# A change to a kernel

A Trainium2 kernel in Tile. Each change is traced through the code before it is run; then its result is given, and at the end why.

## The inputs

From the reference program:

~~~python
D_MODEL = 1024
BATCH = 1
SEQ = 512
DEPTH = 2
SSM_GROUPS = 32
SSM_GROUP_CH = 16
SSM_WIDTH = SSM_GROUPS * SSM_GROUP_CH
SSM_STATE = 64
DT_MIN = 1e-3
DT_MAX = 1e-1
ATTN_HEADS = 4
ATTN_HEAD_DIM = 64
ATTN_V_DIM = 2 * ATTN_HEAD_DIM
QK_WIDTH = ATTN_HEADS * 2 * ATTN_HEAD_DIM
ATTN_WIDTH = ATTN_HEADS * ATTN_V_DIM
Q_BLOCK = 128
NEG_BIG = -1e30
IN_SIZES = (SSM_WIDTH, QK_WIDTH, QK_WIDTH, ATTN_WIDTH, D_MODEL, D_MODEL)
IN_WIDTH = sum(IN_SIZES)
IN_SPLITS = [int(s) for s in np.cumsum(IN_SIZES)[:-1]]
PEER_HEADS = 8
PEER_N_KEYS = 128
PEER_N_EXPERTS = PEER_N_KEYS * PEER_N_KEYS
PEER_KEY_DIM = 256
PEER_HALF = PEER_KEY_DIM // 2
PEER_TOPK = 16
PEER_TOKEN_BLOCK = 128
RMS_EPS = 1e-6
kernel_name = 'hybrid_s5_diffattn_peer_adaln'
~~~

The reference program's inputs, by name, type and shape:

~~~text
x: float32 [1, 512, 1024]
c: float32 [1, 1024]
ada_w: float32 [2, 1024, 6144]
ada_b: float32 [2, 6144]
norm1_w: float32 [2, 1024]
norm2_w: float32 [2, 1024]
w_in: float32 [2, 1024, 4096]
ssm_log_dt: float32 [2, 32]
ssm_a_re: float32 [2, 32, 64]
ssm_a_im: float32 [2, 32, 64]
ssm_b_re: float32 [2, 32, 64, 16]
ssm_b_im: float32 [2, 32, 64, 16]
ssm_c_re: float32 [2, 32, 16, 64]
ssm_c_im: float32 [2, 32, 16, 64]
ssm_d: float32 [2, 32, 16]
ssm_glu_w: float32 [2, 512, 2048]
q_norm_w: float32 [2, 64]
k_norm_w: float32 [2, 64]
lambda_q1: float32 [2, 64]
lambda_k1: float32 [2, 64]
lambda_q2: float32 [2, 64]
lambda_k2: float32 [2, 64]
subln_w: float32 [2, 128]
attn_up_w: float32 [2, 512, 1024]
w_out: float32 [2, 1024, 1024]
peer_wq: float32 [2, 1024, 2048]
peer_k1: float32 [2, 128, 128]
peer_k2: float32 [2, 128, 128]
peer_u: float32 [2, 16384, 1024]
peer_v: float32 [2, 16384, 1024]
~~~

## The kernel

This version passes the check below. Parts that the changes do not touch are left out, as marked.

~~~python
import math
from contextlib import ExitStack, contextmanager
import concourse.bass as bass
import concourse.tile as tile
from concourse import mybir
from concourse._compat import with_exitstack
from concourse.masks import make_identity
F32 = mybir.dt.float32
F32R = mybir.dt.float32r
BF16 = mybir.dt.bfloat16
I32 = mybir.dt.int32
U32 = mybir.dt.uint32
# ... lines 13 to 15 left out
DEPTH = 2
D = 1024
SEQ = 512
NK = 128
NEXP = NK * NK
HEADS = 4
PH = 8
TOPK = 16
EPS = 1e-6
NEG = -3.4028235e38
RND = 12582912.0
TABW = 1024 + 512 + 128
DENSE = (1, 2, 3)
# ... lines 29 to 40 stand in the diff
def run(stream):
    for _ in stream:
        pass
@with_exitstack
def trunk(ctx, tc, x, c, ada_w, ada_b, n1, n2, w_in, log_dt, a_re, a_im, b_re, b_im, c_re, c_im, dsk,
          glu_w, qn, kn, lam, subln, up_w, w_out, wq, pk, u_tab, v_tab, u_t, out):
    nc = tc.nc
    V, S, G, T = nc.vector, nc.scalar, nc.gpsimd, nc.tensor
    ctx.enter_context(nc.allow_non_contiguous_dma(reason="small layout loads"))
    const = ctx.enter_context(tc.tile_pool(name="const", bufs=1))
    dram = ctx.enter_context(tc.tile_pool(name="dram", bufs=1, space=bass.MemoryType.DRAM))
    keep = ctx.enter_context(tc.tile_pool(name="keep", bufs=1))
    wp = ctx.enter_context(tc.tile_pool(name="wp", bufs=4))
    sgp = ctx.enter_context(tc.tile_pool(name="sgp", bufs=3))
    sm = ctx.enter_context(tc.tile_pool(name="sm", bufs=3))
    @contextmanager
    def phase(name, sb, psum):
        with ExitStack() as st:
            yield [st.enter_context(tc.tile_pool(name=name + n, bufs=b)) for n, b in sb] + [
                st.enter_context(tc.tile_pool(name=name + n, bufs=b, space=bass.MemoryType.PSUM)) for n, b in psum]
# ... lines 61 to 66 left out
    ones = const.tile([128, 128], F32, name="ones")
    V.memset(ones, 1.0)
    iota128 = const.tile([128, 128], F32, name="iota128")
    G.iota(iota128, pattern=[[1, 128]], base=0, channel_multiplier=0, allow_small_or_imprecise_dtypes=True)
# ... lines 71 to 73 left out
    G.affine_select(out=causal, in_=causal, pattern=[[-1, 128]], compare_op=ALU.is_ge, fill=-1e30, base=0,
                    channel_multiplier=1)
    xm = [dram.tile([SEQ, D], F32, name=f"xm{l}") for l in range(DEPTH)]
# ... lines 77 to 80 left out
    wd = [dram.tile([8 * NT, 128, 128, 16], F32, name=f"wd{l}") for l in range(DEPTH)]
# ... lines 82 to 84 left out
    csil = const.tile([128, 8], F32, name="csil")
    S.activation(csil, ccol, AF.Tanh, scale=0.5)
    V.tensor_scalar(csil, csil, 0.5, 0.5, op0=ALU.mult, op1=ALU.add)
    V.tensor_tensor(csil, csil, ccol, op=ALU.mult)
    mags, carries, dcols, lams, pks, cols = [], [], [], [], [], []
    def layer_consts(l):
# ... lines 91 to 102 left out
        nc.scalar.dma_start(lt, lam[l:l + 1].to_broadcast([128, 4, 64]))
        V.tensor_tensor(lt[:, 0:2], lt[:, 0:2], lt[:, 2:4], op=ALU.mult)
        l2 = sm.tile([128, 2], F32, name="l2")
        V.reduce_sum(l2, lt[:, 0:2], axis=AX.X)
        S.activation(l2, l2, AF.Exp)
        nl = keep.tile([128, 1], F32, name=f"nlam{l}")
        V.tensor_tensor(nl, l2[:, 1:2], l2[:, 0:1], op=ALU.subtract)
        V.tensor_scalar(nl, nl, linit, None, op0=ALU.subtract)
        lams.append(nl)
# ... lines 112 to 118 stand in the diff
            return sm.tile([128, 16], F32, name=f"t16_{cnt[0]}", bufs=1)
        def tt(o, a, b, op):
            V.tensor_tensor(o, a, b, op=op)
        lr, li, dt = t16(), t16(), t16()
# ... lines 123 to 125 left out
        G.tensor_tensor(dt, ebase, dt, op=ALU.pow)
        mag = keep.tile([128, 16], F32, name=f"mag{l}")
        tt(mag, lr, dt, ALU.mult)
        G.tensor_tensor(mag, ebase, mag, op=ALU.pow)
# ... lines 130 to 136 left out
        V.tensor_scalar(n, n, RND, None, op0=ALU.subtract)
        c1, c2 = 6.28125, 1.9350051879882812e-3
        c3 = 2 * math.pi - c1 - c2
        for cc in (c1, c2, c3):
            V.scalar_tensor_tensor(th, n, -cc, th, op0=ALU.mult, op1=ALU.add)
        hv, z, sn, cs = n, t16(), t16(), t16()
        V.tensor_scalar(hv, th, 0.5, None, op0=ALU.mult)
# ... lines 144 to 150 left out
        V.scalar_tensor_tensor(sn, sn, 1.0, hv, op0=ALU.add, op1=ALU.mult)
        poly(cs, [-1.0 / f(14), 1.0 / f(12), -1.0 / f(10), 1.0 / f(8), -1.0 / f(6), 1.0 / f(4), -1.0 / f(2)])
        ct, st_ = t16(), t16()
        V.scalar_tensor_tensor(st_, cs, 1.0, sn, op0=ALU.add, op1=ALU.mult)
        V.tensor_scalar(st_, st_, 2.0, None, op0=ALU.mult)
# ... lines 156 to 160 left out
        V.tensor_scalar(nr, nr, 1.0, None, op0=ALU.subtract)
# ... lines 162 to 168 left out
        tt(fr, fr, t1, ALU.add)
# ... lines 170 to 172 left out
        tt(fi, fi, t1, ALU.subtract)
        tt(fi, fi, den, ALU.mult)
        def b16(a):
            return a.unsqueeze(2).to_broadcast([128, 16, 16])
        bri = tp.tile([128, 2, 16, 16], F32, name="bri", tag="zq")
# ... lines 178 to 184 stand in the diff
        tt(bb[:, 1], bri[:, 1], b16(fr), ALU.mult)
        tt(t2, bri[:, 0], b16(fi), ALU.mult)
# ... lines 187 to 193 stand in the diff
                    V.tensor_copy(blk[64 * h:64 * h + 64, :, j, 32 * j + 16 * h:32 * j + 16 * h + 16],
                                  bb[64 * h:64 * h + 64, k].rearrange("p (s j) h -> p s j h", j=4)[:, :, j])
            for q in range(4):
                tr = ptr()
                for j in range(4):
                    T.transpose(tr[:, 128 * j:128 * j + 128], blk[:, q, j], ident)
                bo = tp.tile([128, 2, 256], F32, name="bo", tag="wT")
                S.copy(bo, tr.rearrange("p (a n) -> p a n", a=2))
                nc.sync.dma_start(tabd[l][2 * q:2 * q + 2, :, 1024 + 256 * k:1280 + 256 * k].rearrange("a p n -> p a n"),
                                  bo)
                yield
# ... lines 205 to 211 stand in the diff
            V.tensor_copy(ctv[sl, :, :, 0, 16 * h:16 * h + 16], cri[sl, 0].rearrange("p (a s) h -> p a s h", s=2))
            V.tensor_scalar(ctv[sl, :, :, 1, 16 * h:16 * h + 16], cri[sl, 1].rearrange("p (a s) h -> p a s h", s=2),
                            -1.0, None, op0=ALU.mult)
        nc.sync.dma_start(tabd[l][:, :, 1536:].rearrange("a p n -> p a n"),
# ... lines 216 to 223 stand in the diff
            w = 1
            while w < 256:
                lr_ = er[:, :, w - 1:w].to_broadcast([128, 2, w])
                li_ = ei[:, :, w - 1:w].to_broadcast([128, 2, w])
                tt(er[:, :, w:2 * w], er[:, :, 0:w], lr_, ALU.mult)
                tt(tmp[:, :, 0:w], ei[:, :, 0:w], li_, ALU.mult)
                tt(er[:, :, w:2 * w], er[:, :, w:2 * w], tmp[:, :, 0:w], ALU.subtract)
                tt(ei[:, :, w:2 * w], ei[:, :, 0:w], lr_, ALU.mult)
                tt(tmp[:, :, 0:w], er[:, :, 0:w], li_, ALU.mult)
                tt(ei[:, :, w:2 * w], ei[:, :, w:2 * w], tmp[:, :, 0:w], ALU.add)
                w *= 2
            nc.sync.dma_start(tabd[l][a, :, 0:1024], e.rearrange("p c s n -> p (c s n)"))
            yield
    def load_w(src, col, rows):
        res = []
        for k in range(rows // 512):
            t = wp.tile([128, 4, 512], F32, name="wt")
# ... lines 241 to 260 stand in the diff
            if j // 2 in (1, 4):
                b = sgp.tile([128, 512], F32, name="sg")[0:1]
                nc.scalar.dma_start(b, (n1 if j < 6 else n2)[l:l + 1, 512 * (j % 2):512 * (j % 2) + 512])
                V.scalar_tensor_tensor(r, r, 1.0, b, op0=ALU.add, op1=ALU.mult)
            nc.scalar.dma_start(md[l][j // 2:j // 2 + 1, 512 * (j % 2):512 * (j % 2) + 512], r)
            yield
    def row(l, j, t):
        nc.scalar.dma_start(t, md[l][j:j + 1].to_broadcast([128, D]))
        return t
    def rstd_of(ss, n, width):
        r = sm.tile([128, 16], F32, name="rstd")
# ... lines 272 to 278 stand in the diff
        uT = fp.tile([128, 4, SEQ], F32, name="uT")
        yT = fp.tile([128, 4, SEQ], F32, name="yT")
        attT = fp.tile([128, HEADS, SEQ], F32, name="attT")
# ... lines 282 to 288 stand in the diff
            return trp.tile([128, 512], F32, name="tr")
        def but():
            return bup.tile([128, 512], F32, name="bu")
        def sgt():
            return sgp.tile([128, 512], F32, name="sg")
# ... lines 294 to 296 left out
        def tok(i):
            return slice(128 * i, 128 * i + 128)
        def to_T(src, i, put):
            for k in range(0, 8, 4):
                tr = trt()
# ... lines 302 to 304 left out
        def put_mod(o):
            def put(k, i, tr):
                for j in range(4):
# ... lines 308 to 310 left out
                    else:
                        S.activation(hT[:, k + j, tok(i)], tr[:, j], AF.Identity, bias=sh, scale=s1)
            return put
        def put_copy(k, i, tr):
            S.copy(hT[:, k:k + 4, tok(i)], tr)
        def normed(xt, xn):
            ss = sm.tile([128, 1], F32, name="ss")
            S.activation(xn, xt, AF.Square, accum_out=ss)
            r = rstd_of(ss, D, 1)
            V.tensor_scalar(xn, xt, r, None, op0=ALU.mult)
# ... lines 321 to 328 stand in the diff
                yield
        def zmm(w, act, i, nk):
            p = mmt()
            for k in range(nk):
                T.matmul(p, act[:, k, tok(i)], w[k], start=(k == 0), stop=(k == nk - 1))
            return p
        def z_u():
            w = load_w(w_in[l], 0, D)
# ... lines 337 to 342 left out
        def ssm(hf):
            mag, cr = mags[l], carries[l]
            hs = slice(256 * hf, 256 * hf + 256)
            for q in range(4):
                xs, tabs = [], []
                for a in (2 * q, 2 * q + 1):
                    tab = tp.tile([128, 2048], F32, name="tab")
                    nc.sync.dma_start(tab[:, 0:TABW], tabd[l][a])
                    tabs.append(tab)
                    er, ei = tab[:, 0:512], tab[:, 512:1024]
                    bbv = tab[:, 1024:1536].rearrange("p (k s n) -> p k s n", k=2, s=2)
                    bu = []
                    for k in range(2):
                        p = but()
                        for s in range(2):
# ... lines 358 to 365 stand in the diff
                    V.tensor_tensor(wt[:, 1], bu[0], ei, op=ALU.mult)
                    G.tensor_tensor(vt[:, 0], vt[:, 0], wt[:, 0], op=ALU.add)
                    G.tensor_tensor(vt[:, 1], vt[:, 1], wt[:, 1], op=ALU.subtract)
                    for k in range(2):
                        for s in range(2):
                            st = 2 * a + s
                            V.tensor_tensor_scan(yt[:, k, 256 * s:256 * s + 256],
                                                 mag[:, st:st + 1].to_broadcast([128, 256]),
# ... lines 374 to 386 left out
                for b in range(2):
                    ctv = tabs[b][:, 1536:1664].rearrange("p (s k n) -> p s k n", s=2, k=2)
# ... lines 389 to 393 left out
                yy = tp.tile([128, 256], F32, name="yy")
# ... lines 395 to 397 left out
        def qkv():
            for which in (2, 3, 1):
                w = load_w(w_in[l], 512 * which, D)
                for i in range(4):
                    p = zmm(w, hT, i, 8)
                    if which == 3:
                        S.copy(vv[:, i], p)
                        yield
                        continue
                    dst, cidx = ((kT, 1), (qT, 0))[which == 1]
                    zq = tp.tile([128, 512], F32, name="zq")
                    S.activation(zq, p, AF.Square)
                    ss8 = sm.tile([128, 8], F32, name="ss8")
                    V.reduce_sum(ss8, zq.rearrange("p (g n) -> p g n", g=8), axis=AX.X)
                    r = rstd_of(ss8, 64, 8)
                    V.tensor_tensor(zq.rearrange("p (g n) -> p g n", g=8), p.rearrange("p (g n) -> p g n", g=8),
                                    r.unsqueeze(2).to_broadcast([128, 8, 64]), op=ALU.mult)
                    tr = trt()
                    for h in range(HEADS):
                        T.transpose(tr[:, 128 * h:128 * h + 128], zq[:, 128 * h:128 * h + 128], ident)
                    S.mul(dst[:, :, tok(i)], tr.rearrange("p (h n) -> p h n", h=HEADS), cols[l][:, cidx:cidx + 1])
                    yield
        def attention(i):
            nk = 128 * (i + 1)
            ops = atp.tile([128, 512], F32, name="at")
            for h in range(HEADS):
                sc = scp.tile([128, 2, 512], F32, name="sc")
                for k in range(2):
                    T.matmul(sc[:, k, :nk], qT[64 * k:64 * k + 64, h, tok(i)], kT[64 * k:64 * k + 64, h, :nk],
                             start=True, stop=True)
                V.tensor_tensor(sc[:, :, nk - 128:nk], sc[:, :, nk - 128:nk],
                                causal.unsqueeze(1).to_broadcast([128, 2, 128]), op=ALU.add)
                nm = sm.tile([128, 2], F32, name="nm")
                V.tensor_reduce(nm, sc[:, :, :nk], axis=AX.X, op=ALU.max, negate=True)
                pe = tp.tile([128, 2, 512], F32, name="pe", bufs=1)
                sums = sm.tile([128, 2], F32, name="sums")
                for k in range(2):
                    S.activation(pe[:, k, :nk], sc[:, k, :nk], AF.Exp, bias=nm[:, k:k + 1],
                                 accum_out=sums[:, k:k + 1])
                rc = sm.tile([128, 2], F32, name="rc")
                V.reciprocal(rc, sums)
                V.tensor_tensor(rc[:, 1:2], rc[:, 1:2], lams[l], op=ALU.mult)
                S.mul(pe[:, 1, :nk], pe[:, 1, :nk], rc[:, 1:2])
                V.scalar_tensor_tensor(pe[:, 0, :nk], pe[:, 0, :nk], rc[:, 0:1], pe[:, 1, :nk], op0=ALU.mult,
                                       op1=ALU.add)
                tr = trt()
                for b in range(i + 1):
                    T.transpose(tr[:, 128 * b:128 * b + 128], pe[:, 0, 128 * b:128 * b + 128], ident)
                wT = tp.tile([128, 512], F32, name="wT")
                S.copy(wT[:, :nk], tr[:, :nk])
                for b in range(i + 1):
                    T.matmul(ops[:, 128 * h:128 * h + 128], wT[:, 128 * b:128 * b + 128],
                             vv[:, b, 128 * h:128 * h + 128], start=(b == 0), stop=(b == i))
                yield
            oo = tp.tile([128, 512], F32, name="zq")
            S.activation(oo, ops, AF.Square)
            ss4 = sm.tile([128, 4], F32, name="ss4")
            V.reduce_sum(ss4, oo.rearrange("p (g n) -> p g n", g=4), axis=AX.X)
            r = rstd_of(ss4, 128, 4)
            V.tensor_tensor(oo.rearrange("p (g n) -> p g n", g=4), ops.rearrange("p (g n) -> p g n", g=4),
                            r.unsqueeze(2).to_broadcast([128, 4, 128]), op=ALU.mult)
            tr = trt()
            for h in range(HEADS):
                T.transpose(tr[:, 128 * h:128 * h + 128], oo[:, 128 * h:128 * h + 128], ident)
            S.mul(attT[:, :, tok(i)], tr.rearrange("p (h n) -> p h n", h=HEADS), cols[l][:, 2:3])
            yield
        def gate_s(tiles, mg):
            for n in range(2):
                w = load_w(w_in[l], 2048 + 512 * n, D)
                for i in tiles:
                    if n == 0:
                        mg[i] = b4()
                    S.activation(mg[i][:, 512 * n:512 * n + 512], zmm(w, hT, i, 8), AF.Sigmoid)
                    yield
        def branches(tiles, mg):
            for n in range(2):
                sl = slice(512 * n, 512 * n + 512)
                wv = load_w(glu_w[l], 512 * n, 512)
                wg = load_w(glu_w[l], 1024 + 512 * n, 512)
                for i in tiles:
                    pg = zmm(wg, yT, i, 4)
                    sg = sgt()
                    S.activation(sg, pg, AF.Sigmoid)
                    G.tensor_tensor(sg, sg, mg[i][:, sl], op=ALU.mult)
                    pv = zmm(wv, yT, i, 4)
                    V.tensor_tensor(mg[i][:, sl], pv, sg, op=ALU.mult)
                    yield
            for n in range(2):
                sl = slice(512 * n, 512 * n + 512)
                wa = load_w(w_in[l], 3072 + 512 * n, D)
                wu = load_w(up_w[l], 512 * n, 512)
                for i in tiles:
                    pg = zmm(wa, hT, i, 8)
                    sg = sgt()
                    S.activation(sg, pg, AF.Sigmoid)
                    pu = zmm(wu, attT, i, 4)
                    V.tensor_tensor(sg, pu, sg, op=ALU.mult)
                    G.tensor_tensor(mg[i][:, sl], mg[i][:, sl], sg, op=ALU.add)
                    yield
        def project(tiles, mg):
            for i in tiles:
                to_T(mg[i], i, put_copy)
            g1 = row(l, 2, b4())
            ws = [load_w(w_out[l], 512 * n, D) for n in range(2)]
            for i in tiles:
                xt = b4()
                nc.sync.dma_start(xt, xsrc[tok(i)])
                for n in range(2):
                    sl = slice(512 * n, 512 * n + 512)
                    p = zmm(ws[n], hT, i, 8)
                    tmp = sgt()
                    V.tensor_tensor(tmp, p, g1[:, sl], op=ALU.mult)
                    G.tensor_tensor(xt[:, sl], xt[:, sl], tmp, op=ALU.add)
                    yield
                nc.sync.dma_start(xm[l][tok(i)], xt)
                xn = b4()
                normed(xt, xn)
                to_T(xn, i, put_mod(2))
                if i in DENSE:
                    nc.sync.dma_start(hd[l][:, DENSE.index(i)], hT[:, :, tok(i)])
                else:
                    s2 = row(l, 4, b4())
                    V.tensor_tensor(xn, xn, s2, op=ALU.mult)
                    sh2 = row(l, 3, b4())
                    G.tensor_tensor(xn, xn, sh2, op=ALU.add)
                    nc.sync.dma_start(h0[l], xn)
                yield
        def top16(src, n, vals, ids):
            tmp = tp.tile([128, 256], F32, name="tk")
            V.max(vals[:, 0:8], src)
            V.match_replace(tmp[:, :n], vals[:, 0:8], src, NEG)
            V.max(vals[:, 8:16], tmp[:, :n])
            V.max_index(ids[:, 0:8], vals[:, 0:8], src)
            V.max_index(ids[:, 8:16], vals[:, 8:16], tmp[:, :n])
        def route(tiles, csv, e12, idx):
            t0, n = 128 * tiles[0], 128 * len(tiles)
# ... lines 534 to 540 stand in the diff
                    for k in range(8):
                        T.matmul(pq, w[k][:, o:o + 128], hT[:, k, t0:t0 + n], start=(k == 0), stop=(k == 7))
                    S.copy(pqT[:, s, :n], pq)
                for j, i in enumerate(tiles):
                    pss = but()
                    for s in range(2):
                        T.matmul(pss[:, 128 * s:128 * s + 128], pqT[:, s, tok(j)], pks[l][:, s], start=True, stop=True)
# ... lines 548 to 562 left out
                    V.tensor_copy(ijf, ij)
                    for s in range(2):
                        oh = tp.tile([128, TOPK, TOPK], F32, name="oh")
                        V.tensor_tensor(oh, ijf[:, s].unsqueeze(2).to_broadcast([128, TOPK, TOPK]),
                                        iota16.unsqueeze(1).to_broadcast([128, TOPK, TOPK]), op=ALU.is_equal)
                        G.tensor_tensor(oh, oh, i16f[:, s].unsqueeze(1).to_broadcast([128, TOPK, TOPK]), op=ALU.mult)
                        V.reduce_sum(e12[i][:, s, hp], oh, axis=AX.X)
                    yield
            for i in tiles:
                g = csv[i]
                mx = sm.tile([128, PH], F32, name="mx")
                V.tensor_copy(mx.unsqueeze(2), g[:, :, 0:1])
                V.tensor_tensor(g, g, mx.unsqueeze(2).to_broadcast([128, PH, TOPK]), op=ALU.subtract)
                S.activation(g, g, AF.Exp)
                sg8 = sm.tile([128, PH], F32, name="sg8")
                V.reduce_sum(sg8, g, axis=AX.X)
                V.reciprocal(sg8, sg8)
                V.tensor_tensor(g, g, sg8.unsqueeze(2).to_broadcast([128, PH, TOPK]), op=ALU.mult)
                if i in idx:
                    e = e12[i]
# ... lines 583 to 589 stand in the diff
                T.transpose(tr[:, 128 * k:128 * k + 128], e12[:, k].rearrange("p a b -> p (a b)"), ident)
            T.transpose(tr[:, 256:384], g.rearrange("p a b -> p (a b)"), ident)
            eg = tp.tile([128, 3, 128], F32, name="eg", tag="pqT")
            S.copy(eg, tr[:, 0:384].rearrange("p (k n) -> p k n", k=3))
            ghi = tp.tile([128, 128], F32R, name="ghi", tag="tk")
            V.tensor_copy(ghi, eg[:, 2])
            glo = sm.tile([128, 128], F32, name="glo", bufs=2)
            V.tensor_tensor(glo, eg[:, 2], ghi, op=ALU.subtract)
            gh = sm.tile([128, 128], F32, name="gh", bufs=2)
            V.tensor_copy(gh, ghi)
            yield
            io = iota128.unsqueeze(1).to_broadcast([128, 8, 128])
            def wide(a, o):
                return a[:, o:o + 8].unsqueeze(2).to_broadcast([128, 8, 128])
# ... lines 604 to 615 stand in the diff
                if b % 2 == 0:
                    stg = tp.tile([128, 128, 16], F32, name="stg", tag="tab")
                for q in range(2):
                    p = but().rearrange("p (t e) -> p t e", t=4)
                    for j in range(4):
                        jj = 4 * q + j
# ... lines 622 to 628 stand in the diff
        mg = {}
# ... lines 630 to 662 stand in the diff
            hx = wp.tile([128, 2, D], F32, name="wt")[:, 0].rearrange("p (k n) -> p k n", k=8)
            nc.sync.dma_start(hx, hd[l][:, d])
# ... lines 665 to 746 stand in the diff
        g2 = row(l, 5, gp.tile([128, D], F32, name="gt"))
        V.tensor_tensor(acc, acc, g2, op=ALU.mult)
# ... lines 749 to 778 stand in the diff
_INS = ['x', 'c', 'ada_w', 'ada_b', 'n1', 'n2', 'w_in', 'log_dt', 'a_re', 'a_im', 'b_re', 'b_im', 'c_re', 'c_im',
        'dsk', 'glu_w', 'qn', 'kn', 'lam', 'subln', 'up_w', 'w_out', 'wq', 'pk', 'u_tab', 'v_tab', 'u_t']
_OUTS = [((SEQ, D), 'float32')]
# ... lines 782 to 805 left out
def kernel(**inputs):
# ... lines 807 to 814 left out
    for name in _INS:
        a = _np.ascontiguousarray(laid[name])
        arrays[f"in_{name}_dram"] = a
        args.append(nc.dram_tensor(f"in_{name}_dram", a.shape, _mybir.dt.from_np(a.dtype), kind="ExternalInput").ap())
    for i, (shape, dtype) in enumerate(_OUTS):
        dt = _mybir.dt.from_np(_np.dtype(dtype))
        args.append(nc.dram_tensor(f"out_{i}_dram", shape, dt, kind="ExternalOutput").ap())
# ... lines 822 to 825 left out
~~~

## The check

Each version is built for the chip and then run in the instruction-level simulator with its race detector on. The run must end, and the outputs must be finite and agree with the reference within bounds. A version can fail by a data race, a semaphore race, a deadlock, NaN or inf, wrong values, a read of memory that it has not written, or a refusal by the build. The simulator fills memory that was never written with NaN and refuses most reads of bytes that still belong to an earlier tile. Tile gives a tile its slot at its first write; tiles of one tag take their slots in the order in which the code first writes them, while other ready work may be reordered; a deadlock over slots is found when the kernel is built.

## Change 1, to the kernel above

~~~diff
--- before.py
+++ after.py
@@ -29,12 +29,14 @@
 NT = len(DENSE)
 ND = 128 * NT
 def interleave(*streams):
+    run(interleaved(*streams))
+def interleaved(*streams):
     live = [[iter(s), n, 0] for s, n in streams]
     while live:
         live.sort(key=lambda e: e[2] / e[1])
         e = live[0]
         try:
-            next(e[0])
+            yield next(e[0])
             e[2] += 1
         except StopIteration:
             live.remove(e)
@@ -112,7 +114,7 @@
         k2 = keep.tile([128, 2, 128], F32, name=f"pk{l}")
         nc.scalar.dma_start(k2, pk[l])
         pks.append(k2)
-    def ssm_tables(l, tp, ptr):
+    def ssm_tables(l, tp, bp, ptr):
         cnt = [0]
         def t16():
             cnt[0] += 1
@@ -178,7 +180,7 @@
         nc.scalar.dma_start(bri[:, 0], b_re[l])
         nc.scalar.dma_start(bri[:, 1], b_im[l])
         bb = tp.tile([128, 2, 16, 16], F32, name="bb", tag="pe", bufs=1)
-        t2 = tp.tile([128, 16, 16], F32, name="t2", tag="sw", bufs=1)
+        t2 = tp.tile([128, 16, 16], F32, name="t2", tag="sw")
         tt(bb[:, 0], bri[:, 0], b16(fr), ALU.mult)
         tt(t2, bri[:, 1], b16(fi), ALU.mult)
         tt(bb[:, 0], bb[:, 0], t2, ALU.subtract)
@@ -187,7 +189,7 @@
         tt(bb[:, 1], bb[:, 1], t2, ALU.add)
         yield
         for k in range(2):
-            blk = tp.tile([128, 4, 4, 128], F32, name="blk", tag="tab")
+            blk = bp.tile([128, 4, 4, 128], F32, name="blk", tag="attT")
             G.memset(blk, 0.0)
             for h in range(2):
                 for j in range(4):
@@ -205,7 +207,7 @@
         cri = tp.tile([128, 2, 16, 16], F32, name="cri", tag="zq")
         nc.scalar.dma_start(cri[:, 0], c_re[l])
         nc.scalar.dma_start(cri[:, 1], c_im[l])
-        ctv = tp.tile([128, 8, 2, 2, 32], F32, name="ctv", tag="sy", bufs=1)
+        ctv = bp.tile([128, 8, 2, 2, 32], F32, name="ctv", tag="attT")
         G.memset(ctv, 0.0)
         for h in range(2):
             sl = slice(64 * h, 64 * h + 64)
@@ -216,8 +218,8 @@
                           ctv.rearrange("p a s k n -> p a (s k n)"))
         yield
         for a in range(8):
-            e = tp.tile([128, 2, 2, 256], F32, name="e", tag="sv", bufs=2 if l == 0 else 1)
-            tmp = tp.tile([128, 2, 128], F32, name="etmp", tag="sw", bufs=1)
+            e = tp.tile([128, 2, 2, 256], F32, name="e", tag="sv")
+            tmp = tp.tile([128, 2, 128], F32, name="etmp", tag="sw")
             er, ei = e[:, 0], e[:, 1]
             V.tensor_copy(er[:, :, 0:1], ct[:, 2 * a:2 * a + 2].unsqueeze(2))
             V.tensor_copy(ei[:, :, 0:1], st_[:, 2 * a:2 * a + 2].unsqueeze(2))
@@ -241,20 +243,25 @@
             nc.sync.dma_start(t, src[512 * k:512 * k + 512, col:col + 512].rearrange("(k p) n -> p k n", p=128))
             res += [t[:, j] for j in range(4)]
         return res
-    def mods(l, chunks, pool, psum, tag, kk=4):
+    def mods(l, chunks, pool, psum, tag, kk=4, cact=None):
         for j in chunks:
-            r = sgp.tile([128, 512], F32, name="sg")
+            r = sgp.tile([128, 512], F32, name="sg") if cact is None else None
             for k in range(8):
                 if k % kk == 0:
                     w = pool.tile([128, kk, 512], F32, name="wt" if kk == 4 else "aw")
                     nc.sync.dma_start(w, ada_w[l, 128 * k:128 * (k + kk), 512 * j:512 * j + 512].rearrange(
                         "(k p) n -> p k n", p=128))
-                if k == 0:
+                if cact is not None:
+                    if k == 0:
+                        p = psum.tile([128, 512], F32, name=tag)
+                    T.matmul(p, cact[:, k], w[:, k % kk], start=(k == 0), stop=(k == 7))
+                elif k == 0:
                     V.tensor_scalar(r, w[:, 0], csil[:, 0:1], None, op0=ALU.mult)
                 else:
                     V.scalar_tensor_tensor(r, w[:, k % kk], csil[:, k:k + 1], r, op0=ALU.mult, op1=ALU.add)
-            p = psum.tile([128, 512], F32, name=tag)
-            T.matmul(p, ones, r, start=True, stop=True)
+            if cact is None:
+                p = psum.tile([128, 512], F32, name=tag)
+                T.matmul(p, ones, r, start=True, stop=True)
             r = sgp.tile([128, 512], F32, name="sg")[0:1]
             nc.scalar.dma_start(r, ada_b[l:l + 1, 512 * j:512 * j + 512])
             V.tensor_tensor(r, p[0:1], r, op=ALU.add)
@@ -272,7 +279,7 @@
         V.tensor_scalar(r[:, :width], ss, 1.0 / n, EPS, op0=ALU.mult, op1=ALU.add)
         G.tensor_tensor(r[:, :width], r[:, :width], nhalf[:, :width], op=ALU.pow)
         return r[:, :width]
-    def front(l, xsrc, fp, tp, mmp, bup, trp, scp, atp, spec):
+    def front(l, xsrc, xtiles, fp, tp, mmp, bup, trp, scp, atp, spec):
         kT = fp.tile([128, HEADS, SEQ], F32, name="kT")
         vv = fp.tile([128, 4, 512], F32, name="vv")
         qT = fp.tile([128, HEADS, SEQ], F32, name="qT")
@@ -282,7 +289,7 @@
         hT = fp.tile([128, 8, SEQ], F32, name="hT")
         mcol = sm.tile([128, 4, 8], F32, name="mcol", bufs=1)
         def b4():
-            return tp.tile([128, D], F32, name="b4", bufs=6)
+            return tp.tile([128, D], F32, name="b4", bufs=5)
         def mmt():
             return mmp.tile([128, 512], F32, name="mm")
         def trt():
@@ -321,8 +328,11 @@
         def norm1():
             load_cols(0, 0)
             for i in range(4):
-                xt = b4()
-                nc.sync.dma_start(xt, xsrc[tok(i)])
+                if i in xtiles:
+                    xt = xtiles[i]
+                else:
+                    xt = b4()
+                    nc.sync.dma_start(xt, xsrc[tok(i)])
                 xn = b4()
                 normed(xt, xn)
                 to_T(xn, i, put_mod(0))
@@ -358,8 +368,8 @@
                             T.matmul(p[:, 256 * s:256 * s + 256], bbv[:, k, s], uT[:, q, hs], start=True, stop=True)
                         bu.append(p)
                     vt = tp.tile([128, 2, 512], F32, name="sv")
-                    wt = tp.tile([128, 2, 512], F32, name="sw", bufs=1)
-                    yt = tp.tile([128, 2, 512], F32, name="sy", bufs=1)
+                    wt = tp.tile([128, 2, 512], F32, name="sw")
+                    yt = tp.tile([128, 2, 512], F32, name="sy")
                     V.tensor_tensor(vt[:, 0], bu[0], er, op=ALU.mult)
                     V.tensor_tensor(wt[:, 0], bu[1], ei, op=ALU.mult)
                     V.tensor_tensor(vt[:, 1], bu[1], er, op=ALU.mult)
@@ -534,7 +544,7 @@
             for hp in range(PH):
                 if hp % 2 == 0:
                     w = load_w(wq[l], 256 * hp, D)
-                pqT = tp.tile([128, 2, ND], F32, name="pqT")
+                pqT = tp.tile([128, 2, 256], F32, name="pqT")
                 for s in range(2):
                     pq = mmt()[:, :n]
                     o = 256 * (hp % 2) + 128 * s
@@ -583,7 +593,7 @@
                     V.scalar_tensor_tensor(e[:, 0], e[:, 0], 128.0, e[:, 1], op0=ALU.mult, op1=ALU.add)
                     V.tensor_scalar(idx[i], e[:, 0], float(l * NEXP), None, op0=ALU.add)
                 yield
-        def gates(i, e12, g):
+        def gates(i, e12, g, slots):
             d = DENSE.index(i)
             tr = trt()
             for k in range(2):
@@ -604,12 +614,9 @@
             stg = None
             for b in range(16):
                 o = 8 * b
-                oa = tp.tile([128, 8, 128], F32, name="oa", tag="sw", bufs=1)
+                oa, ob, ah, al = (t[:, b % 2] for t in slots)
                 V.tensor_tensor(oa, wide(eg[:, 0], o), io, op=ALU.is_equal)
-                ob = tp.tile([128, 8, 128], F32R, name="ob", tag="sv")
                 V.tensor_tensor(ob, wide(eg[:, 1], o), io, op=ALU.is_equal)
-                ah = tp.tile([128, 8, 128], F32R, name="ah", tag="sy", bufs=1)
-                al = tp.tile([128, 8, 128], F32R, name="al", tag="pe", bufs=1)
                 for j in range(8):
                     S.mul(ah[:, j], oa[:, j], gh[:, o + j:o + j + 1])
                 G.tensor_tensor(al, oa, wide(glo, o), op=ALU.mult)
@@ -622,7 +629,7 @@
                         T.matmul(p[:, j], ob[:, jj], al[:, jj], start=True, stop=False)
                         T.matmul(p[:, j], ob[:, jj], ah[:, jj], start=False, stop=True)
                     o4 = 8 * (b % 2) + 4 * q
-                    (S.copy if q else V.tensor_copy)(stg[:, :, o4:o4 + 4].rearrange("p e t -> p t e"), p)
+                    (S.copy if q or b % 2 else V.tensor_copy)(stg[:, :, o4:o4 + 4].rearrange("p e t -> p t e"), p)
                 if b % 2:
                     nc.sync.dma_start(wd[l][8 * d + b // 2], stg)
                 yield
@@ -630,33 +637,45 @@
         csv = {i: (keep if i not in DENSE else fp).tile([128, PH, TOPK], F32, name=f"csv{i}_{l}") for i in range(4)}
         e12 = {i: fp.tile([128, 2, PH, TOPK], F32, name=f"e12_{i}") for i in range(4)}
         idx = {i: keep.tile([128, PH, TOPK], I32, name=f"idx{i}_{l}") for i in range(4) if i not in DENSE}
+        def att():
+            for i in range(4):
+                yield from attention(i)
+        def ssms():
+            yield from ssm(0)
+            yield from ssm(1)
+        first, second = (1, 2), (3,)
+        rest = [i for i in range(4) if i not in DENSE]
+        def feed():
+            yield from qkv()
+            yield from att()
         run(norm1())
         spec("normed")
         run(z_u())
-        interleave((ssm(0), 12), (qkv(), 12))
-        first = [i for i in range(4) if i in DENSE]
-        rest = [i for i in range(4) if i not in DENSE]
-        def att(tiles):
-            for i in tiles:
-                yield from attention(i)
-        interleave((ssm(1), 12), (att(first), 15), (gate_s(first, mg), 6))
+        interleave((ssms(), 24), (feed(), 32), (gate_s(first, mg), 4 + 6))
         spec("gates")
         load_cols(3, 2)
+        slots = [fp.tile([128, 2, 8, 128], dt, name=f"oh{k}", tag=tg)
+                 for k, (dt, tg) in enumerate(((F32, "kT"), (F32R, "vv"), (F32R, "qT"), (F32R, "uT")))]
+        def after(tiles):
+            yield from route(tiles, csv, e12, idx)
+            for i in tiles:
+                if i in DENSE:
+                    yield from gates(i, e12[i], csv[i], slots)
+        def late(tiles):
+            yield from gate_s(tiles, mg)
+            yield from branches(tiles, mg)
+            yield from project(tiles, mg)
         run(branches(first, mg))
         run(project(first, mg))
-        def late():
-            yield from att(rest)
-            yield from gate_s(rest, mg)
-            yield from branches(rest, mg)
-            yield from project(rest, mg)
+        def rest_last():
+            yield from late(rest)
             yield from route(rest, csv, e12, idx)
-        def routed():
-            yield from route(first, csv, e12, idx)
-            for i in first:
-                yield from gates(i, e12[i], csv[i])
-        interleave((routed(), 27 + 51), (late(), 32))
+        def more():
+            yield from late(second)
+            yield from interleaved((after(second), 26), (rest_last(), 18))
+        interleave((after(first), 16 + 34), (more(), 10 + 26 + 18))
         return [(csv[i].rearrange("p a b -> p (a b)"), idx[i].rearrange("p a b -> p (a b)")) for i in rest]
-    def dense(l, xsrc, xdst, dp, pacc, psd):
+    def dense(l, xsrc, xdst, dp, pacc, psd, pace, xtiles):
         hh = dp.tile([128, 8, NT, 128], F32R, name="hh", bufs=1)
         hl = dp.tile([128, 8, NT, 128], F32R, name="hl", bufs=1)
         for d in range(NT):
@@ -665,82 +684,105 @@
             S.copy(hh[:, :, d], hx)
             V.tensor_tensor(hl[:, :, d], hx, hh[:, :, d], op=ALU.subtract)
         acc = [[pacc.tile([128, 512], F32, name=f"acc{t}{n}") for n in range(2)] for t in range(NT)]
-        def split(src, name):
+        def split(src, name, eng):
             hi = dp.tile([128, D], F32R, name=name + "h")
             lo = dp.tile([128, D], F32R, name=name + "l")
             S.copy(hi, src)
-            G.tensor_tensor(lo, src, hi, op=ALU.subtract)
-            return hi, lo
-        wt = None
-        for a in range(64):
-            ut = wp.tile([128, 2, D], F32, name="wt")
-            nc.sync.dma_start(ut, u_t[l, a])
-            vt = wp.tile([128, 2, D], F32, name="wt")
-            nc.sync.dma_start(vt, v_tab[l * NEXP + 256 * a:l * NEXP + 256 * a + 256].rearrange("(c p) d -> p c d", p=128))
-            if a % 4 == 0:
-                wt = dp.tile([128, 8 * NT, 8, 16], F32, name="wt8", bufs=2)
-                nc.sync.dma_start(wt, wd[l][:, :, 2 * a:2 * a + 8].rearrange("b p e t -> p b e t"))
-            for cc in range(2):
-                uh, ul = split(ut[:, cc], "u")
-                uh, ul = (t.rearrange("p (k n) -> p k n", k=8) for t in (uh, ul))
-                sp = psd.tile([128, 512], F32, name="s")[:, :ND]
-                for k in range(8):
-                    hk, lk = (t[:, k].rearrange("p a b -> p (a b)") for t in (hh, hl))
-                    T.matmul(sp, ul[:, k], hk, start=(k == 0), stop=False)
-                    T.matmul(sp, uh[:, k], lk, start=False, stop=False)
-                    T.matmul(sp, uh[:, k], hk, start=False, stop=(k == 7))
-                ge = dp.tile([128, ND], F32, name="ge")
-                S.activation(ge, sp, AF.Gelu_apprx_tanh)
-                gv = ge.rearrange("p (b t) -> p b t", t=16)
-                V.tensor_tensor(gv, gv, wt[:, :, 2 * (a % 4) + cc], op=ALU.mult)
-                gh = dp.tile([128, ND], F32R, name="gh")
-                gl = dp.tile([128, ND], F32R, name="gl")
-                S.copy(gh, ge)
-                V.tensor_tensor(gl, ge, gh, op=ALU.subtract)
-                vh, vl = split(vt[:, cc], "v")
-                first, last = a == 0 and cc == 0, a == 63 and cc == 1
-                for t in range(NT):
-                    ts = slice(128 * t, 128 * t + 128)
-                    for n in range(2):
-                        ns = slice(512 * n, 512 * n + 512)
-                        T.matmul(acc[t][n], gl[:, ts], vh[:, ns], start=first, stop=False)
-                        T.matmul(acc[t][n], gh[:, ts], vl[:, ns], start=False, stop=False)
-                        T.matmul(acc[t][n], gh[:, ts], vh[:, ns], start=False, stop=last)
+            return hi, lo, eng.tensor_tensor(lo, src, hi, op=ALU.subtract).ins
+        wts, vts = {}, {}
+        def scores(ch):
+            a, cc = divmod(ch, 2)
+            if cc == 0:
+                ut = wp.tile([128, 2, D], F32, name="wt")
+                nc.sync.dma_start(ut, u_t[l, a])
+                vt = wp.tile([128, 2, D], F32, name="wt")
+                nc.sync.dma_start(vt, v_tab[l * NEXP + 256 * a:l * NEXP + 256 * a + 256].rearrange(
+                    "(c p) d -> p c d", p=128))
+                vts[a] = (ut, vt)
+            if ch % 8 == 0:
+                wt = dp.tile([128, 8 * NT, 8, 16], F32, name="wt8")
+                nc.sync.dma_start(wt, wd[l][:, :, ch:ch + 8].rearrange("b p e t -> p b e t"))
+                wts[ch // 8] = wt
+            uh, ul, last = split(vts[a][0][:, cc], "u", G)
+            pace[0] = last
+            uh, ul = (t.rearrange("p (k n) -> p k n", k=8) for t in (uh, ul))
+            sp = psd.tile([128, 512], F32, name="s")[:, :ND]
+            for k in range(8):
+                hk, lk = (t[:, k].rearrange("p a b -> p (a b)") for t in (hh, hl))
+                T.matmul(sp, ul[:, k], hk, start=(k == 0), stop=False)
+                T.matmul(sp, uh[:, k], lk, start=False, stop=False)
+                T.matmul(sp, uh[:, k], hk, start=False, stop=(k == 7))
+            ge = dp.tile([128, ND], F32, name="ge", bufs=3)
+            S.activation(ge, sp, AF.Gelu_apprx_tanh)
+            gv = ge.rearrange("p (b t) -> p b t", t=16)
+            V.tensor_tensor(gv, gv, wts[ch // 8][:, :, ch % 8], op=ALU.mult)
+            gh = dp.tile([128, ND], F32R, name="gh", bufs=3)
+            gl = dp.tile([128, ND], F32R, name="gl", bufs=3)
+            S.copy(gh, ge)
+            V.tensor_tensor(gl, ge, gh, op=ALU.subtract)
+            vh, vl, pace[1] = split(vts[a][1][:, cc], "v", V)
+            return gh, gl, vh, vl
+        def values(ch, gh, gl, vh, vl):
+            first, last = ch == 0, ch == 127
+            for t in range(NT):
+                ts = slice(128 * t, 128 * t + 128)
+                for n in range(2):
+                    ns = slice(512 * n, 512 * n + 512)
+                    T.matmul(acc[t][n], gl[:, ts], vh[:, ns], start=first, stop=False)
+                    T.matmul(acc[t][n], gh[:, ts], vl[:, ns], start=False, stop=False)
+                    T.matmul(acc[t][n], gh[:, ts], vh[:, ns], start=False, stop=last)
+        pend = []
+        for ch in range(128):
+            pend.append(scores(ch))
+            if ch >= 1:
+                values(ch - 1, *pend[ch - 1])
             yield
+        values(127, *pend[127])
         for t in range(NT):
             i = DENSE[t]
-            xt = wp.tile([128, 2, D], F32, name="wt")[:, 0]
+            xg = wp.tile([128, 2, D], F32, name="wt")
+            xt = xg[:, 0]
             nc.sync.dma_start(xt, xsrc[128 * i:128 * i + 128])
-            g2 = row(l, 5, wp.tile([128, 2, D], F32, name="wt")[:, 0])
+            g2 = row(l, 5, xg[:, 1])
             for n in range(2):
                 sl = slice(512 * n, 512 * n + 512)
                 V.tensor_tensor(g2[:, sl], acc[t][n], g2[:, sl], op=ALU.mult)
-                G.tensor_tensor(xt[:, sl], xt[:, sl], g2[:, sl], op=ALU.add)
+                V.tensor_tensor(xt[:, sl], xt[:, sl], g2[:, sl], op=ALU.add)
             nc.sync.dma_start(xdst[128 * i:128 * i + 128], xt)
-    def sparse(l, i, r, xsrc, xdst, gp, rp):
+            xtiles[i] = xt
+    def sparse(l, i, r, xsrc, xdst, gp, rp, pace):
         g, idx = r
         act = sm.tile([128, 128], F32, name="act", bufs=1)
         junk = rp.tile([128, D], BF16, name="junk")
         h2 = rp.tile([128, D], F32, name="h2")
         nc.sync.dma_start(h2, h0[l])
+        acc = rp.tile([128, D], F32, name="acc")
+        yield
+        tiles = []
         def gather(tab, k):
             t = gp.tile([128, D], F32, name="gt")
-            G.indirect_dma_start(out=t, out_offset=None, in_=tab,
-                                 in_offset=bass.IndirectOffsetOnAxis(ap=idx[:, k:k + 1], axis=0))
-            return t
-        for k in range(128):
-            t = gather(u_tab, k)
-            V.scalar_tensor_tensor(junk, t, 1.0, h2, op0=ALU.mult, op1=ALU.mult, accum_out=act[:, k:k + 1])
-            yield
-        S.activation(act, act, AF.Gelu_apprx_tanh)
-        V.tensor_tensor(act, act, g, op=ALU.mult)
-        acc = rp.tile([128, D], F32, name="acc")
-        for k in range(128):
-            t = gather(v_tab, k)
-            if k == 0:
-                V.tensor_scalar(acc, t, act[:, k:k + 1], None, op0=ALU.mult)
-            else:
-                V.scalar_tensor_tensor(acc, t, act[:, k:k + 1], acc, op0=ALU.mult, op1=ALU.add)
+            with tc.issue_after(pace[0]):
+                G.indirect_dma_start(out=t, out_offset=None, in_=tab,
+                                     in_offset=bass.IndirectOffsetOnAxis(ap=idx[:, k:k + 1], axis=0))
+            tiles.append(t)
+        def use(n):
+            with tc.issue_after(pace[1]):
+                t, k = tiles[n], n % 128
+                if n < 128:
+                    V.scalar_tensor_tensor(junk, t, 1.0, h2, op0=ALU.mult, op1=ALU.mult, accum_out=act[:, k:k + 1])
+                elif k == 0:
+                    V.tensor_scalar(acc, t, act[:, k:k + 1], None, op0=ALU.mult)
+                else:
+                    V.scalar_tensor_tensor(acc, t, act[:, k:k + 1], acc, op0=ALU.mult, op1=ALU.add)
+            if n == 127:
+                S.activation(act, act, AF.Gelu_apprx_tanh)
+                V.tensor_tensor(act, act, g, op=ALU.mult)
+        lag = 3
+        for n in range(256 + lag):
+            if n < 256:
+                gather(u_tab if n < 128 else v_tab, n % 128)
+            if n >= lag:
+                use(n - lag)
             yield
         xt = gp.tile([128, D], F32, name="gt")
         nc.sync.dma_start(xt, xsrc[128 * i:128 * i + 128])
@@ -749,30 +791,34 @@
         V.tensor_tensor(xt, xt, acc, op=ALU.add)
         nc.sync.dma_start(xdst[128 * i:128 * i + 128], xt)
     layer_consts(0)
+    xtiles = {}
     for l in range(DEPTH):
         xs = x if l == 0 else xe[l - 1]
         xo = out if l == DEPTH - 1 else xe[l]
         with phase(f"f{l}", [("fp", 1), ("tp", 2)], [("mm", 2), ("bu", 2), ("tr", 1), ("sc", 1), ("at", 1)]) as (
                 fp, tp, mmp, bup, trp, scp, atp):
             if l == 0:
-                run(mods(0, range(4), wp, mmp, "mm"))
+                cact = fp.tile([128, 8, 128], F32, name="cact", tag="yT")
+                V.tensor_copy(cact, csil.unsqueeze(2).to_broadcast([128, 8, 128]))
+                run(mods(0, range(4), wp, mmp, "mm", cact=cact))
             def spec(where):
                 if l > 0:
                     return
                 if where == "normed":
-                    run(ssm_tables(0, tp, lambda: trp.tile([128, 512], F32, name="tr")))
+                    run(ssm_tables(0, tp, fp, lambda: trp.tile([128, 512], F32, name="tr")))
                 else:
                     run(mods(0, range(4, 12), wp, mmp, "mm"))
-            rs = front(l, xs, fp, tp, mmp, bup, trp, scp, atp, spec)
+            rs = front(l, xs, xtiles, fp, tp, mmp, bup, trp, scp, atp, spec)
         with phase(f"d{l}", [("dp", 2), ("gp", 5), ("rp", 1), ("ap", 1), ("aw", 3)],
                    [("pacc", 1), ("psd", 2)]) as (dp, gp, rp, ap, aw, pacc, psd):
-            streams = [(dense(l, xm[l], xo, dp, pacc, psd), 64)]
+            pace, xtiles = [None, None], {}
+            streams = [(dense(l, xm[l], xo, dp, pacc, psd, pace, xtiles), 128)]
             for i, r in zip([i for i in range(4) if i not in DENSE], rs):
-                streams.append((sparse(l, i, r, xm[l], xo, gp, rp), 256 * 1.5))
+                streams.append((sparse(l, i, r, xm[l], xo, gp, rp, pace), 262))
             if l + 1 < DEPTH:
                 def ahead():
                     layer_consts(l + 1)
-                    yield from ssm_tables(l + 1, ap, lambda: psd.tile([128, 512], F32, name="s"))
+                    yield from ssm_tables(l + 1, ap, ap, lambda: psd.tile([128, 512], F32, name="s"))
                     yield from mods(l + 1, range(12), aw, psd, "s", kk=2)
                 streams.append((ahead(), 34))
             interleave(*streams)
~~~

### Trace

1. The diff, hunk by hunk.
 - `interleave` now runs a new generator, `interleaved`, with the same sort by `e[2] / e[1]`.
 - `ssm_tables` takes `bp`; `blk` and `ctv` move to tag `attT`; `t2`, `e`, `etmp` lose their `bufs`.
 - `mods` gets `cact`, a broadcast `csil` used as the stationary operand, accumulated in one PSUM tile.
 - `front` takes `xtiles`; `b4` goes from 6 to 5 slots; norm1 may read `xtiles[i]`.
 - `sw` and `sy` take 2 slots; `pqT` becomes [128,2,256].
 - `gates` uses `slots` (tags kT, vv, qT, uT), indexed by `b % 2`.
 - The schedule of front becomes nested: `after(first)` against `more()`.
 - `dense` runs one chunk behind with `scores`/`values`; `ge`, `gh`, `gl` take 3 slots; `xg` holds x and g2.
 - `sparse` gathers with `issue_after` and a lag of 3.
 - The driver adds `cact` in tag `yT`, `pace` and `xtiles`.

2. `cact`: [128,8,128] F32 is 4096 B in the 8192 B slot of `yT`. `V.tensor_copy(cact, csil...)` writes it before `mods` reads it. The product `cact[:,k].T @ w` gives sum over p of csil[p,k]·w[p,n] in every row, the sum that `ones` gave. `p` is allocated at k=0, started at k=0 and stopped at k=7. `yT` is first written later, in ssm. Closed.

3. `attT`: `blk` is 4·4·128·4 = 8192 B, equal to attT; `ctv` is 4096 B. Slot order is blk, blk, ctv, then attT at its first write in attention. In phase d, `ap` has 1 slot and the same sequence. Closed.

4. Do the `slots` alias live data? Tags kT, vv, qT and uT are last read in attention, or in ssm for uT, and the interleave containing `ssms()` and `feed()` ends before `slots` is written. Each is 2·8·128·4 = 8192 B. Two gates streams write the same halves, but each b trip writes and reads without a yield in between, so Tile's tracking orders them. Closed.

5. Dense: `vh`/`vl` have 2 slots. `scores(ch)` writes after `values(ch-2)` was issued, so the slot frees. `gh`/`gl` have 3. `ut`/`vt` for a and a+1 fill the 4 wt slots; `split` at cc=1 is their last read. First chunk: start=True at ch=0 per accumulator; last: stop at 127. `values(127)` runs after the loop. Closed.

6. `xtiles`: three `xg` tiles hold 3 of 4 wt slots. Layer 1's `norm1` reads them before `z_u` asks for wt tiles; only `i=0` is loaded from `xsrc`. `xt` was written by DMA and by `V.tensor_tensor`. Closed.

7. Sparse: `pace` is set in the first `scores`, and sparse's first step ends at its first `yield` before any gather; dense is first in the stable sort. At lag 3, gt holds at most 4 of 5 slots. Use 127 precedes use 128, so the Gelu of `act` comes in time. Closed.

8. Phase d space: ge, gh and gl add 3·1536 = 4608 B; moving ctv into blk's tag saves 4096 B. Net growth is 512 B. The whole total cannot be formed from the printed lines.

9. The front schedule and `wt` (wp, 4 slots). `load_w` over D rows takes 2 tiles. In route `if hp % 2 == 0: w = load_w(...)` keeps w until the odd hp's `pq` matmuls. With the first two tiles, the yield inside `for j` gives two steps per hp; with one tile, one step per hp. Question: how many streams hold w at once? `after(first)` (call it A, weight 50) runs against `more()` (M, weight 54); inside M, `after(second)` (B, 26) runs against `rest_last()` (C, 18).

10. The outer order by fraction: A1, M1, M2, A2, M3, A3, M4, A4, M5, A5, M6, A6, M7, A7, M8, A8, M9, A9, M10, A10, M11. M1–M9 are `late(second)`: gate_s 2 steps, branches 4, project 3.
 - M6: A is past hp2's load (A5), holding 2 tiles; wa takes 2; wu needs a third. wa frees after `pg`, which precedes `pu`, so this drains.
 - M7: project loads 4 tiles while A's hp2 w holds 2. `ws[0]` fits. `ws[1]` waits for A7 (hp3), whose pq comes in code before M8's `zmm(ws[1])`. This drains.

11. Next trips. A9 is hp4, j=0: it loads w (2 slots), still needed at A11 (hp5). A10 is hp4, j=1 and loads nothing. M10 is B's first step, route([3]) hp0: it loads w (2 slots), needed at B's hp1 on M12 or later. All 4 wt slots are then held. M11 is C's first step: `gate_s(rest)` calls `load_w(w_in[l], 2048, D)`, 2 more tiles, then `zmm` with `p = mmt()`.
 That load needs A's or B's w released. A's release needs `pq = mmt()` of hp5, B's needs `pq` of hp1. Both tiles come after C's `p` in code under tag `mm`, and tiles of one tag are first written in code order. So C's p waits for its w, its w waits for a slot, the slot waits for a later pq, and that pq waits for C's p. Reordering other ready work does not open this, because the order within tag `mm` is fixed. The cycle closes.

12. Was it absent before? The old schedule had two streams, `routed()` and `late()`, so at most one route held w beside one other loader. With weights 78 and 32, project started after about 28 route steps, past the 24 that hold w. The third concurrent holder is new.

13. A second place: tag `pqT` (tp, 2 slots). `eg` uses it and is read by `wide(eg[:, 0], o)` through b=15. At C's tenth step, the start of `route(rest)`, B is about 13 steps in and A about 29. B entered gates(3) at step 10 and A entered gates(1) at step 19, so both eg are held. The new pqT waits for a gates stream to end. Its `pss = but()` comes before the gates' later `p = but()` in tag `bu`, so those wait on pss. A second cycle of the same kind, independent of step 11.

14. Other checks: `stg` in tag `tab`, two gates streams, two slots, each freed by its own DMA; closes. `glo`/`gh` have 2 slots for two streams; closes. `project` in C begins when B has done about 9 steps, past its last w; closes.

15. Weighing. The arithmetic, slot sharing of `slots`, `cact` and `xtiles` hold. The nested interleave lets three streams need 6 wt slots of 4 at M11, and later three need `pqT` slots of 2. Both close on the same fixed tag order and do not depend on run-time speed. The forecast is that the build finds a cycle over slots in layer 0's front, at the first gate load of `rest_last` while two routes hold their weights.

Verdict before the run: it deadlocks (chance of passing: 7 in 100).

### Result

The version deadlocked.

~~~text
DeadlockException: Deadlock detected!
Tile wt_3478 (needed by I-3479, InstDMACopy from kernel.py::243) is waiting for a slot of tag 'wt' (without tag= or offset=, a tile's tag is its name) of pool 'wp' (bufs=4); all of that tag's slots are held by wt_3305, wt_3307, wt_3371, wt_3373.
If the tiles on a line above must be live at the same time, raise bufs= for their tag or give some of them another tag.
  line 868, in kernel: with _tile.TileContext(nc) as tc:
~~~

## Trying a fix

Step 11 found it: wt_3478, the load_w DMA at kernel.py::243, is the gate load; wt_3305, wt_3307, wt_3371 and wt_3373 are two routes' weights, filling bufs=4. Route weights must die before a yield. Step 13's eg needs storage outside pqT; its own e12 and g suffice.

~~~diff
--- before.py
+++ after.py
@@ -543,12 +543,12 @@
             t0, n = 128 * tiles[0], 128 * len(tiles)
             for hp in range(PH):
-                if hp % 2 == 0:
-                    w = load_w(wq[l], 256 * hp, D)
+                w = wp.tile([128, 8, 256], F32, name="wt")
+                nc.sync.dma_start(w, wq[l][0:D, 256 * hp:256 * hp + 256].rearrange("(k p) n -> p k n", p=128))
                 pqT = tp.tile([128, 2, 256], F32, name="pqT")
                 for s in range(2):
                     pq = mmt()[:, :n]
-                    o = 256 * (hp % 2) + 128 * s
+                    o = 128 * s
                     for k in range(8):
-                        T.matmul(pq, w[k][:, o:o + 128], hT[:, k, t0:t0 + n], start=(k == 0), stop=(k == 7))
+                        T.matmul(pq, w[:, k, o:o + 128], hT[:, k, t0:t0 + n], start=(k == 0), stop=(k == 7))
                     S.copy(pqT[:, s, :n], pq)
                 for j, i in enumerate(tiles):
@@ -600,10 +600,11 @@
                 T.transpose(tr[:, 128 * k:128 * k + 128], e12[:, k].rearrange("p a b -> p (a b)"), ident)
             T.transpose(tr[:, 256:384], g.rearrange("p a b -> p (a b)"), ident)
-            eg = tp.tile([128, 3, 128], F32, name="eg", tag="pqT")
-            S.copy(eg, tr[:, 0:384].rearrange("p (k n) -> p k n", k=3))
+            eg = [e12[:, k].rearrange("p a b -> p (a b)") for k in range(2)] + [g.rearrange("p a b -> p (a b)")]
+            for k in range(3):
+                S.copy(eg[k], tr[:, 128 * k:128 * k + 128])
             ghi = tp.tile([128, 128], F32R, name="ghi", tag="tk")
-            V.tensor_copy(ghi, eg[:, 2])
+            V.tensor_copy(ghi, eg[2])
             glo = sm.tile([128, 128], F32, name="glo", bufs=2)
-            V.tensor_tensor(glo, eg[:, 2], ghi, op=ALU.subtract)
+            V.tensor_tensor(glo, eg[2], ghi, op=ALU.subtract)
             gh = sm.tile([128, 128], F32, name="gh", bufs=2)
             V.tensor_copy(gh, ghi)
@@ -616,6 +617,6 @@
                 o = 8 * b
                 oa, ob, ah, al = (t[:, b % 2] for t in slots)
-                V.tensor_tensor(oa, wide(eg[:, 0], o), io, op=ALU.is_equal)
-                V.tensor_tensor(ob, wide(eg[:, 1], o), io, op=ALU.is_equal)
+                V.tensor_tensor(oa, wide(eg[0], o), io, op=ALU.is_equal)
+                V.tensor_tensor(ob, wide(eg[1], o), io, op=ALU.is_equal)
                 for j in range(8):
                     S.mul(ah[:, j], oa[:, j], gh[:, o + j:o + j + 1])
~~~

Each route trip now takes one wt slot of 8192 B and its last matmul precedes the yield, so only the two ws[1] tiles of project cross a yield beside it. The three transposes finish reading e12 and g before the copies overwrite them, and pqT keeps at most one tile across a yield. No space is added. The remaining risk is the total space, left-out route lines, and the issue_after and xtiles code. Chance of passing: 76 in 100.

The patched version passed the check.

The pass bears out that the patch cures the slot cycle: `route` keeps no `wt` tile over a `yield`, and the nested schedule stays. It gives up one load shared by two `hp` trips for shorter rows. The move of `eg` was not tested alone, so the `pqT` cycle is not proven; no chip ran it. `gate_s(first, mg)` beside `qkv` still fills all four slots, so a stream added there that takes `wt` tiles has to be counted against them. The try's "must die before a yield" is stricter than the fault asks: the message itself also offers a higher `bufs=` or another tag, though whether the space allows either cannot be read from the printed lines. The message does not name the streams that hold the slots; that comes from the recount of step 11.

## Why change 1 failed

The rule, from the stated behaviour of Tile, is that tiles of one tag are first written in code order. If a release needs a tile of another tag, and an earlier tile of that same tag itself depends on the waiter, the release therefore cannot go ahead of the waiter. Before the change only `routed()` and `late()` ran together, and `project` asked for its four `wt` tiles after `route` had finished with its weights.

On a chip. The build stops while the instructions are being ordered, so no program exists and nothing reaches a chip.

The trace in hindsight. The forecast was right and reached the cause. Steps 9 to 11 decided it; recounting the order by `e[2] / e[1]` gives the same A9, M10, A10, M11. Step 12 is slightly off: "project started after about 28 route steps" should be 27, since 11/32 lies between 26/78 and 27/78; its conclusion stands. Step 10 says that `ws[1]` waits for A7, but `project` has one tile in M7, so `ws[0]` has its last read in M7's own `zmm`, which comes before A7 in code and already frees two slots; the load drains either way. Step 13's "about 13" and "about 29" come to 14 and 30 by the same count, which changes nothing in it. No run showed its `pqT` cycle, and the patched version removes what it rests on, because `eg` no longer takes a `pqT` slot. The first result bears out step 11, not step 13. Step 8 rested on an unformed total; the pass of the patched version, which adds no space, shows that the total fits.

To carry over. When generators that hold pool tiles across a `yield` are nested into one more concurrent stream, step the interleave by its weights and count the slots held at each trip. Where a tile has to wait for a slot, check whether every release of that slot needs a tile of another tag that is written, in code order, after one which itself depends on the waiting tile.
